# A change to a kernel

A Trainium2 kernel in raw Bass. Each change is traced through the code before it is run; then its result is given, and at the end why.

## The inputs

From the reference program:

~~~python
D_MODEL = 1024
BATCH = 1
SEQ = 512
DEPTH = 2
GRID_W = 64
CTX_LEN = 256
N_MIXERS = 4
N_MOD = 9
EPS = 1e-6
ROPE_BASE = 10000.0
Q_BLOCK = 128
NEG_INF = -1e30
D_FF = 2816
POOL_WINDOWS = (2, 4, 8, 16)
POOL_GROUPS = len(POOL_WINDOWS)
POOL_G = D_MODEL // POOL_GROUPS
DIFF_HEADS = 8
DIFF_DH = D_MODEL // (2 * DIFF_HEADS)
MLA_HEADS = 16
MLA_Q_RANK = 384
MLA_KV_RANK = 256
MLA_NOPE = 64
MLA_ROPE = 32
MLA_V = D_MODEL // MLA_HEADS
NA_HEADS = 16
NA_DH = D_MODEL // NA_HEADS
NA_KH = 8
NA_KW = 16
kernel_name = 'hybrid_interleaved_dit_ctx_prefix'
_drawn_inputs = setup_inputs
def setup_inputs(seed: int = 0) -> dict:
    key = jax.random.key(seed)
    ks = iter(jax.random.split(key, 40))
    D = D_MODEL
    def nrm(shape, s):
        return jax.random.normal(next(ks), shape, jnp.float32) * s
    def gain(shape):
        return 1.0 + nrm(shape, 0.05)
    nA, nB, nC, nD = (n_layers_of(m) for m in range(N_MIXERS))
    return {
        'x': nrm((BATCH, SEQ, D), 1.0),
        'c': nrm((BATCH, D), 1.0),
        'ctx': nrm((BATCH, CTX_LEN, D), 1.0),
        'c_ctx': nrm((D,), 1.0),
        'ada_w': nrm((DEPTH, D, N_MOD * D), 0.5 * D ** -0.5),
        'ada_b': nrm((DEPTH, N_MOD * D), 0.02),
        'norm_g': gain((DEPTH, 3, D)),
        'ffn_w_in': nrm((DEPTH, 2, D, 2 * D_FF), D ** -0.5),
        'ffn_w_out': nrm((DEPTH, 2, D_FF, D), D_FF ** -0.5),
        'pool_w': nrm((nA, POOL_GROUPS, POOL_G, POOL_G), POOL_G ** -0.5),
        'pool_b': nrm((nA, POOL_GROUPS, POOL_G), 0.02),
        'pool_scale': gain((nA, D)),
        'diff_w_qkv': nrm((nB, D, 3 * D), D ** -0.5),
        'diff_qk_g': gain((nB, 2, DIFF_DH)),
        'diff_lambda': nrm((nB, 4, DIFF_DH), 0.1),
        'diff_sub_g': gain((nB, 2 * DIFF_DH)),
        'diff_w_o': nrm((nB, D, D), D ** -0.5),
        'mla_w_dq': nrm((nC, D, MLA_Q_RANK), D ** -0.5),
        'mla_q_g': gain((nC, MLA_Q_RANK)),
        'mla_w_uq': nrm((nC, MLA_Q_RANK, MLA_HEADS * (MLA_NOPE + MLA_ROPE)), MLA_Q_RANK ** -0.5),
        'mla_w_dkv': nrm((nC, D, MLA_KV_RANK + MLA_ROPE), D ** -0.5),
        'mla_kv_g': gain((nC, MLA_KV_RANK)),
        'mla_w_ukv': nrm((nC, MLA_KV_RANK, MLA_HEADS * (MLA_NOPE + MLA_V)), MLA_KV_RANK ** -0.5),
        'mla_qk_g': gain((nC, 2, MLA_NOPE + MLA_ROPE)),
        'mla_w_o': nrm((nC, MLA_HEADS * MLA_V, D), (MLA_HEADS * MLA_V) ** -0.5),
        'na_w_qkv': nrm((nD, D, 3 * D), D ** -0.5),
        'na_qk_g': gain((nD, 2, NA_DH)),
        'na_rpb': nrm((nD, NA_HEADS, 2 * NA_KH - 1, 2 * NA_KW - 1), 0.5),
        'na_w_o': nrm((nD, D, D), D ** -0.5),
    }
def setup_inputs(seed=0):
    import zlib
    import numpy as np
    out = dict(_drawn_inputs(seed))
    spreads = {}
    factors = {'pool_b': 8.0,
     'pool_scale': 3.896,
     'diff_qk_g': 7.379,
     'diff_lambda': 3.151,
     'diff_sub_g': 5.537}
    for name, (base, spread) in spreads.items():
        noise = np.random.default_rng([zlib.crc32(name.encode()), seed]).standard_normal(out[name].shape)
        drawn = base * np.exp(spread * noise) if base else spread * noise
        out[name] = jnp.asarray(drawn.astype(out[name].dtype))
    for name, factor in factors.items():
        out[name] = (out[name] * factor).astype(out[name].dtype)
    return out
~~~

## The kernel

This version passes the check below. Parts that the changes do not touch are left out, as marked.

~~~python
from contextlib import ExitStack
import numpy as np
import concourse.bass as bass
from concourse import mybir
F32 = mybir.dt.float32
F32R = mybir.dt.float32r
BF16 = mybir.dt.bfloat16
ALU = mybir.AluOpType
ACT = mybir.ActivationFunctionType
AX = mybir.AxisListType
P = 128
D = 1024
DC = D // P
NL, NX = 512, 256
NT = NL + NX
# ... lines 16 to 25 left out
EPS = 1e-6
# ... lines 27 to 33 left out
TT = NT // P
QT = NL // P
# ... lines 36 to 78 left out
def spans(k, before, start, end, lag=1):
# ... lines 80 to 85 left out
def build(nc, x, ctx_in, c, c_ctx, ada_w, ada_b, norm_g, w_in, w_out, pool_w, pool_b, pool_scale,
          w_qkv, qk_g, lam_p, sub_g, w_o, rope, edge, ident_in, out):
    stack = ExitStack()
    with stack:
        def sb(name, shape, dt=F32, on=stack):
            return on.enter_context(nc.sbuf_tensor(name, shape, dt))
        def sem(name):
            return stack.enter_context(nc.semaphore(name))
        xT = sb("xT", [P, DC, NT])
# ... lines 95 to 107 left out
        ident = sb("ident", [P, P])
        ones = sb("ones", [P, P])
        ones_bf = sb("ones_bf", [P, 2], BF16)
        var = sb("var", [P, 2, TT])
        rms = sb("rms", [P, TT])
        par = sb("par", [P, 2, P])
# ... lines 114 to 184 left out
        xstage = sb("xstage", [P, TT, D], F32, tokens_in)
# ... lines 186 to 236 left out
        pv = stack.enter_context(nc.psum_tensor("pv", [P, 4, 512], F32))
        def ps(ch, s):
            return pu[:, ch, 0:NL] if s == 0 else pu[:, 2 + ch, 0:NX]
        def wo_banks(ch, s):
            return pv[:, ch, 0:NL]
        SEG = (slice(0, NL), slice(NL, NT))
# ... lines 243 to 252 left out
        def norm_rope(engine, step, t):
# ... lines 254 to 256 left out
            if t >= QT:
                engine.tensor_tensor(v, v, gqk[:, g:4, :], ALU.mult).then_inc(k_ctx_ready, 1)
# ... lines 259 to 269 left out
            engine.tensor_tensor(qkv[:, t, 0:2 * DV], qk_c[:], qk_s[:], ALU.add).then_inc(qk_ready, 1)
# ... lines 271 to 278 left out
        in_x = [sem(f"in_x{t}") for t in range(TT)]
# ... lines 280 to 283 left out
        par_t = sem("par_t")
        par_ready = sem("par_ready")
        cond_t = sem("cond_t")
        cs_ready = sem("cs_ready")
        xt_done = sem("xt_done")
        x_ready = sem("x_ready")
        first_in = [[sem(f"first_in{g}_{m}") for m in range(2)] for g in range(GROUPS)]
        first_done = sem("first_done")
# ... lines 292 to 295 left out
        rows_ready = sem("rows_ready")
# ... lines 297 to 299 left out
        x_squares = sem("x_squares")
# ... lines 301 to 321 left out
        var_ready = sem("var_ready")
# ... lines 323 to 393 left out
        FIRST_BANK = [pu[:, 0], pu[:, 1], pv[:, 2], pv[:, 3], pu[:, 2], pu[:, 3]]
# ... lines 395 to 401 left out
        TQ = (("q", 0, QT, pv[:, 2]), ("k", 0, QT, pv[:, 3]), ("k", QT, TT, pu[:, 1]))
        def u_banks(g, s):
            return ((pu[:, 0], pu[:, 1]), (pu[:, 2], pv[:, 3]))[g % 2] if s == 0 else ((pu[:, 0],), (pu[:, 2],))[g % 2]
        def y_bank(g, o, s):
            return (pu[:, 3, 0:NL], pv[:, 2, 0:NL])[o] if s == 0 else (pv[:, 3], pu[:, 1], pv[:, 2], pu[:, 3])[g][:, o * NX:(o + 1) * NX]
# ... lines 407 to 421 left out
        def wide_bank(i, c, s):
            r = SEG[0] if i < 5 else HALF[0]
            return pu[:, c, r] if s == 0 else pv[:, 3 - c, 0:NX] if c < 2 else pu[:, c, 0:NX]
# ... lines 425 to 432 left out
        def lat_before(i):
            return 2 * TAILS.index(i) + 2 * wide_before(i)
        def seg(i, s):
            return (SEG if i < 5 else HALF)[s]
        def mod_seg(i, s):
            return s if i < 5 else 0
        def tiles(i, s):
# ... lines 440 to 446 stand in the diff
            return sum(len(r) for r in ROWS[:g]) + ROWS[g].index(m) + 1
        def first_at(m, c_):
            return (2 * m + c_) * P
        def tail_bank(i, ch, s):
            return ps(ch, s) if i < 5 else pu[:, ch, HALF[s]]
        def wide_k(i):
            return DC if i == 5 else BLK_PARTS[WIDE.index(i) + 1][-1][1]
# ... lines 454 to 456 left out
        NORM_K = (0, 1, 2, 0, 1, 2)
        NORM_N = (NT, NT, NT, NT, NT, NL)
        FFN_N = (NT, NT, NT, NL)
# ... lines 460 to 476 left out
        s_hi = (s_part[:, 0], s_part[:, 2], s_part[:, 4], h_hi[:, 0:HK, BLK_HALF[1]])
        s_lo = (s_part[:, 1], s_part[:, 3], s_last[:], h_lo[:, 0:HK, BLK_HALF[1]])
        def sums_at(i, jj):
            return s4_f32[:, 2 * jj:2 * jj + 2, :] if i == S4 else sum_f32[:, i]
        block = stack.enter_context(nc.Block())
        @block.sync
# ... lines 483 to 499 stand in the diff
                u = ada_unit(k, n, layer)
                for b in range(2):
                    sp.wait_ge(ada_half[b], ADA_BASE[k] + n + 1)
                    sp.dma_start(ada_raw[:, b], src[:, b, :, u, :]).then_inc(ada_in[b], 16)
            def load_unit(ch, pair, dst, src):
                sp.wait_ge(split_ready[ch], pair + 1)
                sp.dma_start(dst, src).then_inc(raw_ready[ch], 16)
            def load_block(k):
                wi = w_in[k // 2, k % 2].rearrange("(k p) (u n) -> p k u n", p=P, n=P)
                wo = w_out[k // 2, k % 2].rearrange("(k p) (m n) -> p k m n", p=P, n=P)
                def quarters(g, f):
                    for ch, b in ((GATE, 0), (UP, 0), (UP, 1), (GATE, 1)):
                        sp.wait_ge(blk_free[2 * ch + b], g + 1)
                        sp.dma_start(raw_quarter(ch, b).rearrange("p (k c) -> p k c", k=HK),
# ... lines 514 to 523 left out
                for f0, kp, whole, g0 in BLK_PARTS[k]:
                    n = kp - whole
                    for ch in range(2):
                        sp.wait_ge(split_ready[ch], pair + 1)
                    with sp.Fori(0, n) as i:
                        quarters(g0 + i, f0 + whole + i)
                    for c in range(4):
                        sp.wait_ge(blk_free[c], g0 + n + 1)
                    last = f0 + kp == FC
                    with sp.Fori(0, OUT_PAIRS - int(last)) as m:
# ... lines 534 to 536 left out
                    if last:
                        for ch in range(2):
                            sp.dma_start(last_slot(FFN_NORM[k], w_raw, ch, kp).rearrange("p (k c) -> p k c", k=kp),
# ... lines 540 to 542 left out
                else:
                    for j in range(3):
                        sp.dma_start(head_raw[:, :, j * DV:(j + 1) * DV], wq[:, :, j, 0, :]).then_inc(head_in, 16)
            def load_ffn(n):
# ... lines 547 to 560 left out
                for q in range(PARTS):
# ... lines 562 to 564 left out
                    if q == 0 and ADA_COUNT[n]:
                        for f in range(int(n in (0, 1, 3)), 2):
                            in_pair(0, f, False)
                        sp.wait_ge(h_ready[1], DC * (FFN_IN[n] + 1))
                        load_granule(n, 0, 1 if n == 0 else 2)
                    for lo, hi, ada in spans(n, q * PART_PAIRS, 2 if q == 0 and ADA_COUNT[n] else 0, FP):
                        with sp.Fori(lo, hi) as f:
                            in_pair(q, f, ada)
                        if n == 3 and q == 0 and lo in LOAD_AT:
                            load_granule(3, LOAD_AT[lo], 2)
# ... lines 575 to 586 stand in the diff
            sp.dma_start(edge_sb[:], edge.rearrange("g s e -> (g s e)").partition_broadcast(P)
                          .rearrange("p (g s e) -> p g s e", g=len(WINDOWS), s=4)).then_inc(in_par2, 16)
            sp.dma_start(rope_sb[:], rope.rearrange("t p a d -> p t a d")).then_inc(in_par2, 16)
            for i in range(4):
                sp.dma_start(gqk[:, i, :], qk_g[0, i // 2].partition_broadcast(P)).then_inc(in_par2, 16)
            sp.dma_start(lam_sb[:], lam_p[0].rearrange("a d -> (a d)").partition_broadcast(P)
                          .rearrange("p (a d) -> p a d", a=4)).then_inc(in_par2, 16)
# ... lines 594 to 597 left out
            for ch in range(2):
                sp.wait_ge(unit_done[ch], PAIR_POOL + 1)
# ... lines 600 to 602 left out
            for ch in range(2):
                sp.wait_ge(split_ready[ch], PAIR_WO + 1)
            for h in range(1, HEADS):
                if h > 1:
                    sp.wait_ge(aw_split, 2 * h)
                for j in range(3):
                    sp.dma_start(aw[0][:, :, j * DV:(j + 1) * DV], wq[:, :, j, h, :]).then_inc(aw_ready, 16)
            sp.wait_ge(aw_split, 2 * HEADS)
# ... lines 611 to 614 left out
            sp.wait_ge(pv_done, HEADS)
            for ch in range(2):
                sp.dma_start(last_raw[:, ch, :].rearrange("p (k c) -> p k c", k=DC), wo[:, :, DC - 2 + ch, :]).then_inc(last_in[ch], 16)
# ... lines 618 to 620 left out
            for t in range(QT):
                sp.wait_ge(o_early, QT + t + 1)
                sp.dma_start(o[:, t, 0:EARLY], ostage[:, t, 0:EARLY]).then_inc(out_done, 16)
            for t in range(QT):
                sp.wait_ge(o_late[t % 2], t // 2 + 1)
                sp.dma_start(o[:, t, EARLY:D], ostage[:, t, EARLY:D]).then_inc(out_done, 16)
            sp.wait_ge(out_done, 16 * 2 * QT)
        @block.gpsimd
        def _(gp):
            nc.gpsimd.memset(pstage[:], 0.0).then_inc(par_z, 1)
            nc.gpsimd.memset(ones[:], 1.0).then_inc(const_ready, 1)
            nc.gpsimd.memset(eps4[:], EPS).then_inc(const_ready, 1)
# ... lines 633 to 636 left out
            nc.gpsimd.tensor_tensor(sel[:], ident[0:4, 0:2], ident[0:4, 2:4], ALU.add).then_inc(cs4_ready, 1)
            def add(i, step, r, x0, x1):
                if adds_before(i) + step:
                    gp.wait_ge(sqa_step, adds_before(i) + step)
                nc.gpsimd.tensor_tensor(sqa[:, r], x0, x1, ALU.add).then_inc(sqa_step, 1)
            def sum_chunks(i, at={}):
                n = NORM_N[i]
                if i in WIDE:
                    for m in range(1, DC - 4):
                        gp.wait_ge(sq_ready, sq_before(i) + m + 1)
                        add(i, m - 1, slice(0, n), (sqa if m > 1 else sq[:, 0, :])[:, 0:n], sq[:, m % 2, 0:n])
                    for s_ in range(2):
                        r = seg(i, s_)
                        for m in range(DC - 4, DC - 1):
                            gp.wait_ge(sq_ready, sq_before(i) + 4 * s_ + m + 1)
                            add(i, 3 * s_ + m - 1, r, sqa[:, r], sq[:, m % 2, r])
# ... lines 653 to 672 left out
            def build_windows():
# ... lines 674 to 677 left out
                nc.gpsimd.tensor_tensor(mid, mid, ident[:], ALU.add).then_inc(win_ready, 1)
                c0, c1 = 0, HELD
                for g in range(len(WINDOWS)):
# ... lines 681 to 683 left out
                    nc.gpsimd.tensor_tensor(win[:, g + 1, c0:c1], win[:, g, c0 + up:c1 + up],
                                            win[:, g, c0 - down:c1 - down], ALU.add).then_inc(win_ready, 1)
            def inv_rms_tokens(i, s_):
                t0, t1 = tiles(i, s_)
                gp.wait_ge(var_ready, 2 * i + s_ + 1)
                nc.gpsimd.tensor_tensor(rms[:, t0:t1], var[:, 1, t0:t1], nhalf[:, t0:t1], ALU.pow).then_inc(rms_ready, 1)
# ... lines 690 to 713 left out
            for w in range(2):
                gain = gqk[:, 2 * w:2 * w + 1, :].broadcast_to((P, QT, DH))
                nc.gpsimd.tensor_tensor(rope_g[:, w, :, 0, :], rope_sb[:, :, 0, :], gain, ALU.mult).then_inc(rope_ready, 1)
                gain = gqk[:, 2 * w:2 * w + 1, :].rearrange("p t (a b d) -> p t a b d", a=2, b=2)
                for b in range(2):
                    nc.gpsimd.tensor_tensor(halves(rope_g[:, w, :, 1, :])[:, :, :, b, :],
                                            halves(rope_sb[:, :, 1, :])[:, :, :, b, :],
                                            gain[:, :, :, 1 - b, :].broadcast_to((P, QT, 2, DH // 4)),
                                            ALU.mult).then_inc(rope_ready, 1)
            gp.wait_ge(rope_ready, 6)
            def inv_rms(h, t):
# ... lines 725 to 727 left out
                nc.gpsimd.tensor_tensor(ss[:, row_slot(t), g], ss[:, row_slot(t), g], eps4[:, g], ALU.add).then_inc(rr_step, 1)
# ... lines 729 to 762 left out
        def _(act):
# ... lines 764 to 798 left out
            def square(i, m, ch, chunk):
# ... lines 800 to 802 left out
                act.activation(sq[:, ch, 0:n], xT[:, chunk, 0:n], ACT.Square).then_inc(sq_ready, 1)
# ... lines 804 to 807 left out
            def square_tail(i, s_, ch):
                act.wait_ge(sqa_step, adds_before(i) + DC - 3)
                r = seg(i, s_)
                act.activation(sq[:, ch, r], xT[:, DC - 2 + ch, r], ACT.Square).then_inc(sq_ready, 1)
# ... lines 812 to 832 left out
            def wide_square(i, s_, c):
# ... lines 834 to 839 left out
                act.activation(sq[:, c % 2, r], xT[:, DC - 4 + c, r], ACT.Square).then_inc(sq_ready, 1)
# ... lines 841 to 1022 left out
            def pool_act():
                def chunks(s_, j0):
                    for j in (j0, j0 + 1):
                        norm_hi(1, s_, j)
                        act.activation(xT[:, j, SEG[s_]], xT[:, j, SEG[s_]], ACT.Identity,
                                       bias=pbia[:, s_, j:j + 1]).then_inc(bias_ready[s_], 1)
# ... lines 1029 to 1060 left out
            def take_u(g, s_):
                if g >= 2:
                    act.wait_ge(y_done, 4 * s_ + g - 1)
                for b, bank in enumerate(u_banks(g, s_)):
                    act.wait_ge(u_done, u_before(g, s_) + b + 1)
                    t0 = 2 * b + QT * s_
                    act.activation(usb[:, g % 2, t0:t0 + 2, :], bank.rearrange("p (t o) -> p t o", t=2),
                                   ACT.Copy).then_inc(u_out, 1)
            def pool_squares(g, s_):
                for ch in range(2):
# ... lines 1071 to 1074 left out
                    act.activation(sq[:, ch, SEG[s_]], xT[:, m, SEG[s_]], ACT.Square).then_inc(sq_ready, 1)
# ... lines 1076 to 1103 left out
            def weights_hi(g, i):
                for b in range(2):
                    act.wait_ge(ta_done, 2 * (QT * g + i) + b + 2)
                    act.activation(aT_hi[:, 3 * b:3 * b + 3, i * P:(i + 1) * P],
                                   pv[:, 2 + b, 0:3 * P].rearrange("p (k q) -> p k q", k=3), ACT.Copy).then_inc(ta_hi, 1)
# ... lines 1109 to 1116 left out
            def out_hi(g):
                act.wait_ge(on_ready, g + 3)
                act.activation(h_hi[:, g, 0:NL], oT[:, g, :], ACT.Copy).then_inc(onh_ready, 1)
            def attn_act(h, do_a, do_b, do_c):
# ... lines 1121 to 1156 left out
                if do_a:
                    for b, (w, t0, t1, bank) in enumerate(TQ):
                        act.wait_ge(tq_done, 3 * h + b + 1)
                        dst = qT_hi if w == "q" else kT_hi
                        act.activation(dst[:, t0 * P:t1 * P], bank[:, 0:(t1 - t0) * P], ACT.Copy).then_inc(tq_hi, 1)
                    act.activation(vs_hi[:], qkv[:, :, 2 * DV:], ACT.Copy).then_inc(v_hi, 1)
            act.dma_start(ident[:], ident_in).then_inc(in_cond, 16)
# ... lines 1164 to 1175 left out
            act.activation(cs[:], pv[:, 1, 0:2 * DC], ACT.Silu).then_inc(cs_ready, 1)
            act.wait_ge(cs_ready, 1)
# ... lines 1178 to 1180 left out
            for t in range(TT):
                act.wait_ge(in_x[t], 16)
                if t >= 2:
                    act.wait_ge(x_squares, t - 1)
                act.activation((sq, xn)[t % 2][:].rearrange("p a b -> p (a b)")[:, 0:D], xstage[:, t, :], ACT.Square,
                               accum_out=var[:, 0, t:t + 1]).then_inc(x_squares, 1)
            for ch in range(2):
                split_hi(ch, 0, DC)
            def first_w_hi(g, m):
                act.wait_ge(first_in[g][m], 16)
                if g >= 2:
                    act.wait_ge(first_done, g - 1)
                act.activation(first_hi_of(g)[:, :, m, :], first_raw[:, g, :, m, :], ACT.Copy).then_inc(first_hi, 1)
            def copy_rows(g):
                act.wait_ge(first_row, g)
                act.wait_ge(first_done, g)
                c0 = 2 * P * ROWS[g][0]
                act.activation(sqa[0:4, c0:4 * P], pv[0:4, 2, c0:4 * P], ACT.Copy).then_inc(rows_ready, 1)
            def norm_group(g):
# ... lines 1200 to 1208 stand in the diff
            norm_group(1)
            first_w_hi(3, 0)
            copy_rows(2)
            first_w_hi(3, 1)
            copy_rows(3)
            norm_group(2)
            norm_group(3)
# ... lines 1216 to 1240 left out
        def _(pe):
            def chunk(ch, j, k, x_hi, x_lo, n, banks=ps):
                hi, lo = wslot(w_hi, ch, k), wslot(w_lo, ch, k)
                for i, (w, r) in enumerate(((hi, x_hi), (hi, x_lo), (lo, x_hi))):
                    for s_ in range(2 if n == NT else 1):
                        last = pe.matmul(banks(ch, s_), w[:, j, :], r[:, SEG[s_]], start=(j == 0 and i == 0),
# ... lines 1247 to 1361 left out
            def ffn_pe(k):
                n = FFN_N[k]
                for q in range(PARTS):
# ... lines 1365 to 1383 left out
                    def out_pair(m, ada, wait_mod=0, amid=None):
# ... lines 1385 to 1479 left out
            def sums_most(i, s_):
                pe.wait_ge(sqa_step, adds_before(i) + (6 + 6 * s_ if i == POOL_NORM else 6 + 3 * s_ if i in WIDE else 6 + s_))
                for t in range(*tiles(i, s_)):
                    pe.matmul(sum_cols(s_)[:, t:t + 1], sqa[:, t * P:(t + 1) * P], ones[:, 0:1], start=True, stop=True)
            def sums_last(i, s_):
                pe.wait_ge(sq_ready, sq_before(i) + (8 + 8 * s_ if i == POOL_NORM else 8 + 4 * s_ if i in WIDE else 8 + 2 * s_))
                for t in range(*tiles(i, s_)):
# ... lines 1487 to 1489 left out
            def spread(i, s_):
                t0, t1 = tiles(i, s_)
                pe.wait_ge(rms_ready, 2 * i + s_ + 1)
                for t in range(t0, t1):
                    last = pe.matmul(pv[:, s_, (t - t0) * P:(t - t0 + 1) * P], rms[:, t:t + 1].broadcast_to((P, P)), ident[:],
                                     start=True, stop=True)
                last.then_inc(rs_done, 1)
            def first_products(g, m, cs_=(0, 1), amid=None):
                pe.wait_ge(first_in[g][m], 16)
                if g and (m == 0 or 0 in ROWS[g]):
                    pe.wait_ge(first_mod, 2 * g)
                for c_ in cs_:
                    for j in range(DC):
                        if amid and j % 2 == 0:
                            amid(DC // 2 * c_ + j // 2)
                        last = pe.matmul(pv[:, 3, first_at(m, c_):first_at(m, c_) + P].rearrange("p (n s) -> p n s", s=2),
                                         first_raw[:, g, j, m, c_ * P:(c_ + 1) * P],
                                         cs[:, j::DC].unsqueeze(1).broadcast_to((P, P // 2, 2)),
                                         start=(j == 0), stop=(j == DC - 1))
                if m == 1:
                    last.then_inc(first_done, 1)
            def first_rows(g, m):
                hi, lo = first_hi_of(g), first_view[:, g]
                pe.wait_ge(cs4_ready, 2)
                pe.wait_ge(first_lo, lo_count(g, m))
                for j in range(DC):
                    if m == 1 and j == DC // 2:
                        pe.wait_ge(first_lo_pool, g)
                    for i, w in enumerate((hi, lo)):
                        last = pe.matmul(pv[0:4, 2, 2 * m * P:2 * (m + 1) * P], cs4[:, j, :], w[:, j, m, :],
                                         start=(j == 0 and i == 0), stop=(j == DC - 1 and i == 1))
                if m == 1:
                    last.then_inc(first_row, 1)
            def first_columns(g):
                pe.wait_ge(rows_ready, g)
                pe.wait_ge(first_mod, 2 * g)
                for m in ROWS[g]:
                    for c_ in range(2):
                        last = pe.matmul(pv[:, 3, first_at(m, c_):first_at(m, c_) + 2], sqa[0:4, (2 * m + c_) * P:(2 * m + c_ + 1) * P],
                                         sel[:], start=True, stop=True)
                last.then_inc(first_done, 1)
            def first_pair():
                def chunks(js):
                    for j, ch in [(j, ch) for j in js for ch in range(2)] if DC - 1 not in js else [(j, ch) for ch in range(2) for j in js]:
                        for s_ in range(2):
                            pe.wait_ge(h_ready[s_], j + 1)
                        last = chunk(ch, j, DC, h_hi[:, j], h_lo[:, j], NT)
                        if j == DC - 1:
# ... lines 1538 to 1548 stand in the diff
                chunks((3,))
                first_rows(3, 0)
                first_rows(3, 1)
                first_columns(3)
                chunks((4,))
                chunks((5,))
                chunks((6, 7))
            def project_first():
                def tokens(s_, j):
                    pe.wait_ge(h_ready[s_], 4 * DC + j + 1)
                    for t in range(*tiles(4, s_)):
                        at = 0 if t < QT else DV
                        for i, (x_, w_) in enumerate(((h_hi, 1), (h_hi, 2), (h_lo, 1))):
# ... lines 1562 to 1580 left out
            def project(h, t, j0=0, j1=DC, ahead=False):
# ... lines 1582 to 1584 left out
                for j in range(j0, j1):
                    if t == 0 and j % (DC // 2) == 0:
                        pe.wait_ge(aw_split, 2 * h + 1 + j // (DC // 2))
                    for i, (x_, w_) in enumerate(((h_hi, 1), (h_hi, 2), (h_lo, 1))):
                        last = pe.matmul(pv[:, t % 2, at:3 * DV], x_[:, j, t * P:(t + 1) * P], aw[w_][:, j, at:],
# ... lines 1590 to 1608 left out
            def turn_weights(g, i):
                pe.wait_ge(a_ready, QT * g + i + 3)
                for b in range(2):
                    pe.wait_ge(ta_split, 2 * (QT * g + i) + b + 1)
                    for k in range(3):
                        last = pe.transpose(pv[:, 2 + b, k * P:(k + 1) * P], a[:, (3 * b + k) * P:(3 * b + k + 1) * P], ident[:])
# ... lines 1615 to 1710 left out
            def mix_out(g, s_):
# ... lines 1712 to 1716 left out
                t0, t1 = tiles(1, s_)
                for o in range(2):
                    for t in range(t0, t1):
                        lo, hi = HALO * (t == t0), BAND - HALO * (t == t1 - 1)
                        at = (t - t0) * P - HALO + lo
                        band = (band_ends[:, 0, g] if t == t0 else band_ends[:, 1, g] if t == t1 - 1 else
                                win[:, g + 1, HALO:HALO + BAND])
                        last = pe.matmul(y_bank(g, o, s_)[:, at:at + hi - lo], usb[:, g % 2, t, o * P:(o + 1) * P],
                                         band,
                                         start=(t == t0), stop=(t == t1 - 1), skip_group_check=True)
                        if s_ == 1 and g % 2 == 0 and o == 0 and t == t0:
# ... lines 1728 to 1755 left out
                spread(POOL_NORM, 0)
                mix_out(3, 1)
            pe.sem_inc(ors_done, 1)
            for ch in range(2):
                pe.sem_inc(unit_done[ch], 1)
            pe.sem_inc(ta_done, 1)
            pe.sem_inc(ada_red, 1)
# ... lines 1763 to 1788 stand in the diff
            block_pe(2)
            project_first()
            for j0 in (0, DC // 2):
                for t in range(2):
                    project(1, t, j0, j0 + DC // 2, True)
            turn_qk(0)
            attn_pe(1, True, True, False, 2)
# ... lines 1796 to 1804 left out
            for ch in range(2):
                unit(ch, PAIR_WO + 1, DC, lambda j: h_hi[:, j], lambda j: h_lo[:, j], NL)
# ... lines 1807 to 1809 left out
        def _(dve):
# ... lines 1811 to 1822 left out
            def half_granule(k, n, b):
                c = ADA_BASE[k] + n
                dve.wait_ge(ada_in[b], 16 * (c + 1))
                for i in range(DC // 2):
# ... lines 1827 to 1830 left out
                    for s_ in range(2):
                        w = cs[:, s_ * DC + j:s_ * DC + j + 1]
                        if j == 0:
                            last = dve.tensor_scalar(ada_acc[:, s_, :], ada_raw[:, b, i, :], w, None, ALU.mult)
                        else:
                            last = dve.scalar_tensor_tensor(ada_acc[:, s_, :], ada_raw[:, b, i, :], w, ada_acc[:, s_, :],
                                                            ALU.mult, ALU.add)
# ... lines 1838 to 1882 left out
            def block_u(g, o, p, bank, held, which):
# ... lines 1884 to 1886 left out
                dve.tensor_tensor(o, bank[:, 0:HN], held, ALU.add).then_inc(blk_u, 1)
            def block_c21(g):
                block_u(g, sil[:, BLK_HALF[1]], P4, pu[:, 3], u_held[:, 0], U2)
                dve.tensor_tensor(prod[:, BLK_HALF[1]], u_held[:, 1], p_held[:, 1], ALU.add).then_inc(blk_u, 1)
            def block_prod(g, half):
# ... lines 1892 to 1894 left out
                dve.tensor_tensor(prod[:, r], prod[:, r], sil[:, r], ALU.mult).then_inc(blk_prod, 1)
# ... lines 1896 to 2037 left out
            def ffn_dve(k, nxt):
                n, gk = FFN_N[k], 2 * (k % 2)
                for q in range(PARTS):
# ... lines 2041 to 2052 left out
                    if k == 0 and q == 0:
# ... lines 2054 to 2057 left out
                        dve.tensor_tensor(lam_sb[:, 0::2, :], lam_sb[:, 0::2, :], lam_sb[:, 1::2, :], ALU.mult).then_inc(lam_step, 1)
                        dve.wait_ge(lam_step, 1)
                        dve.tensor_reduce(lam_s[:, 0:2], lam_sb[:, 0::2, :], AX.X, ALU.add).then_inc(lam_step, 1)
# ... lines 2061 to 2081 left out
            def tail_chunk(i, s_, ch):
# ... lines 2083 to 2088 left out
                dve.scalar_tensor_tensor(xT[:, m, r], tail_bank(i, ch, s_), gate[:, gk, gs, m:m + 1], xT[:, m, r], ALU.mult,
                                         ALU.add).then_inc(tail_add if s_ == 0 else psum_used[ch], 1)
            def wide_chunk(i, s_, c):
# ... lines 2092 to 2096 left out
                dve.scalar_tensor_tensor(xT[:, m, r], wide_bank(i, c, s_), gate[:, gk, gs, m:m + 1], xT[:, m, r], ALU.mult,
                                         ALU.add).then_inc(psum_used[c % 2] if s_ else tail_add, 1)
# ... lines 2099 to 2107 left out
            def norm_rms(i, s_):
                t0, t1 = tiles(i, s_)
                n = 2 * (i - 1) + s_ + 1
                dve.wait_ge(var_done, n)
                dve.tensor_scalar(var[:, 0, t0:t1], sum_cols(s_)[:, t0:t1], 1.0 / D, EPS, ALU.mult, ALU.add).then_inc(var_part, 1)
                dve.wait_ge(var_part, n)
                dve.scalar_tensor_tensor(var[:, 1, t0:t1], sum_cols(s_)[:, TT + t0:TT + t1], 1.0 / D, var[:, 0, t0:t1], ALU.mult,
                                         ALU.add).then_inc(var_ready, 1)
            def norm_scale(i, s_, j):
                k, r, ms = NORM_K[i], seg(i, s_), mod_seg(i, s_)
# ... lines 2118 to 2121 left out
                dve.scalar_tensor_tensor(xn[:, j % 2, r], xT[:, j, r], amul[:, k, ms, j:j + 1], pv[:, s_, 0:r.stop - r.start],
                                         ALU.mult, ALU.mult).then_inc(xn_ready[s_], 1)
            def norm_lo(i, s_, j):
                r, ms, sh = seg(i, s_), mod_seg(i, s_), 3 * NORM_K[i] * DC + j
                dve.wait_ge(hhi_ready[s_], DC * i + j + 1)
                dve.scalar_tensor_tensor(h_lo[:, j, r], xn[:, j % 2, r], mod[:, ms, sh:sh + 1], h_hi[:, j, r].bitcast(F32),
                                         ALU.add, ALU.subtract).then_inc(h_ready[s_], 1)
# ... lines 2129 to 2137 left out
            def first_w_lo(g, m):
                dve.wait_ge(first_hi, lo_count(g, m))
                r = slice(0, DC // 2 if m else DC)
                dve.tensor_tensor(first_view[:, g, r, m, :], first_raw[:, g, r, m, :], first_hi_of(g)[:, r, m, :].bitcast(F32),
                                  ALU.subtract).then_inc(first_lo, 1)
            def first_mods(g):
# ... lines 2144 to 2152 left out
                dve.scalar_tensor_tensor(amul[:, 0, :, 2 * g:2 * g + 2], mod[:, :, DC + 2 * g:DC + 2 * g + 2], 1.0,
                                         par[:, 0:1, c0:c0 + 2].broadcast_to((P, 2, 2)), ALU.add, ALU.mult).then_inc(first_mod, 1)
                dve.wait_ge(first_mod, 2 * g + 2)
            def add_group(g, s_):
                dve.wait_ge(y_done, 4 * s_ + g + 1)
                for o in range(2):
                    m = 2 * g + o
                    dve.wait_ge(bias_ready[s_], m + 1)
                    dve.scalar_tensor_tensor(xT[:, m, SEG[s_]], y_bank(g, o, s_), pscl[:, s_, m:m + 1], xT[:, m, SEG[s_]],
                                             ALU.mult, ALU.add).then_inc(pt_ready, 1)
            def make_bands():
# ... lines 2164 to 2168 left out
                for g, w in enumerate(WINDOWS):
                    for e_, c0, p0 in ((0, 2 * HALO, 0), (1, HALO, P)):
                        c1 = c0 + P + HALO
                        dve.scalar_tensor_tensor(band_ends[:, e_, g], win[:, 0, c0:c1], -float(w), win[:, g + 1, c0:c1],
                                                 ALU.mult, ALU.add).then_inc(mod_step, 1)
# ... lines 2174 to 2178 left out
                    dve.scalar_tensor_tensor(win[:, g + 1, HALO:HALO + BAND], win[:, 0, HALO:HALO + BAND], -float(w),
                                             win[:, g + 1, HALO:HALO + BAND], ALU.mult, ALU.add).then_inc(band_ready, 1)
# ... lines 2181 to 2231 left out
            def sum_squares(h, t):
# ... lines 2233 to 2237 left out
                dve.tensor_reduce(ss[:, row_slot(t), g:4], qk_sq[:, t % 2, g * DH:2 * DV].rearrange("p (g d) -> p g d", d=DH),
                                  AX.X, ALU.add).then_inc(ss_ready, 1)
            def row_max(step, g, i):
                for c in range(2):
# ... lines 2242 to 2245 left out
                    dve.tensor_scalar(nm[:, i % 2, c:c + 1], mx[:, c:c + 1], -DH ** -0.5, None, ALU.mult).then_inc(nm_ready, 1)
# ... lines 2247 to 2252 left out
            def combine(step, g, i):
# ... lines 2254 to 2258 left out
                dve.scalar_tensor_tensor(a[:], e[:, i % 2, 1, :], rz[:, 1:2], e[:, i % 2, 0, :], ALU.mult,
                                         ALU.add).then_inc(a_ready, 1)
# ... lines 2261 to 2266 left out
            def out_var(g):
                dve.wait_ge(ostat_done, g + 1)
                dve.scalar_tensor_tensor(ovar[:], pu[:, 3, 0:QT], 1.0 / DV, ez[:], ALU.mult, ALU.add).then_inc(ovar_ready, 1)
# ... lines 2270 to 2274 left out
            def out_norm(g):
                dve.wait_ge(ors_done, g + 2)
                o = oT[:, bass.ds(g, 1), :].rearrange("p o q -> p (o q)")
                dve.scalar_tensor_tensor(o, o, subg[:], pu[:, 2, :], ALU.mult, ALU.mult).then_inc(on_ready, 1)
            def out_lo(g):
                dve.wait_ge(onh_ready, g + 1)
                dve.tensor_tensor(h_lo[:, g, 0:NL], oT[:, g, :], h_hi[:, g, 0:NL].bitcast(F32), ALU.subtract).then_inc(on_split, 1)
            rope_link = Steps(dve, rope_step, 0)
            def attn_dve(h, do_a, do_b, do_c):
# ... lines 2284 to 2321 left out
                if do_a:
                    for b, (w, t0, t1, bank) in enumerate(TQ):
                        dve.wait_ge(tq_hi, 3 * h + b + 1)
                        lo, hi = (qT_lo, qT_hi) if w == "q" else (kT_lo, kT_hi)
                        dve.tensor_tensor(lo[:, t0 * P:t1 * P], bank[:, 0:(t1 - t0) * P],
                                          hi[:, t0 * P:t1 * P].bitcast(F32), ALU.subtract).then_inc(tq_split, 1)
# ... lines 2328 to 2335 left out
            dve.sem_inc(ada_step, 1)
            dve.sem_inc(part_ready, 1)
            dve.sem_inc(act_ready, 1)
            dve.sem_inc(a_ready, 2)
            dve.sem_inc(ta_split, 2)
            dve.sem_inc(on_ready, 2)
            dve.sem_inc(qk_step, A_STEPS - (TT - QT))
# ... lines 2343 to 2363 stand in the diff
                    for s_ in range(2):
                        norm_scale(0, s_, j)
                for j in (2 * g, 2 * g + 1):
                    for s_ in range(2):
                        norm_lo(0, s_, j)
                for g_, m in FIRST_LO[g]:
                    first_w_lo(g_, m)
# ... lines 2371 to 2377 left out
            for s_ in range(2):
                last = dve.tensor_tensor(pscl[:, s_, :], gate[:, 1, s_, :], par[:, 0, C_POOL_S:C_POOL_S + DC], ALU.mult)
            mod_link(last)
            for s_ in range(2):
                last = dve.tensor_tensor(pbia[:, s_, :], pscl[:, s_, :], par[:, 1, C_POOL_B:C_POOL_B + DC], ALU.mult)
            mod_link(last)
            for g, w in enumerate(WINDOWS):
                for s_ in range(2):
                    last = dve.tensor_scalar(pscl[:, s_, 2 * g:2 * g + 2], pscl[:, s_, 2 * g:2 * g + 2], 1.0 / w, None, ALU.mult)
# ... lines 2387 to 2389 left out
            dve.tensor_scalar(subg[:], par[:, 1, C_SUB_G:C_SUB_G + 1], 1.0 - LAM_INIT, None, ALU.mult)
# ... lines 2391 to 2405 left out
            dve.tensor_scalar(nlam[:], nlam[:], -LAM_INIT, None, ALU.add).then_inc(lam_step, 1)
# ... lines 2407 to 2418 left out
            for m in range(2):
                for ch in range(2):
                    add_out(ch, PAIR_WO + m, slice(2 * m + ch, 2 * m + ch + 1), 1, NL, ps if m else wo_banks)
# ... lines 2422 to 2462 left out
~~~

## The check

Each version is built for the chip and then run in the instruction-level simulator with its race detector on. The run must end, and the outputs must be finite and agree with the reference within bounds. A version can fail by a data race, a semaphore race, a deadlock, NaN or inf, wrong values, a read of memory that it has not written, or a refusal by the build. The simulator fills memory that was never written with NaN and refuses most reads of bytes that still belong to an earlier tile. The race detector takes semaphore waits and drains, with what follows from them, as order. Queue order serves between TensorE's matmuls and transposes, except in the row-tile case below; on another engine it does not order a compute instruction's write after an earlier compute instruction's read, whatever the distance. It also counts as data races, when nothing orders them, two engines on one PSUM bank and 32-partition quadrant, reads included; two matmuls from different row tiles of one tiling mode into one bank and quadrant; and two Pool instructions in which different Q7 cores both read or both write the same 16 partitions, the cores being counted from each operand's start partition. A wait on an engine's compute instruction covers its earlier compute instructions. Most reads of SBUF or PSUM bytes last written under another tensor's name are refused, padding included.

## Change 1, to the kernel above

~~~diff
--- before.py
+++ after.py
@@ -440,7 +440,7 @@
             return ((0, QT), (QT, TT))[s] if i < 5 else ((0, QT // 2), (QT // 2, QT))[s]
         def sum_cols(s):
             return pv[:, s, s * NX:s * NX + 2 * TT]
-        ROWS = ((), (0, 1), (0, 1), (0, 1))
+        ROWS = ((), (1,), (0, 1), (0, 1))
         def first_hi_of(g):
             return first_hi1[:] if g == 1 else first_view[:, g - 2]
         def lo_count(g, m):
@@ -483,17 +483,18 @@
         def _(sp):
             xr = x.rearrange("b (t p) d -> p (b t) d", p=P)
             cr = ctx_in.rearrange("b (t p) d -> p (b t) d", p=P)
-            for t in range(TT):
-                sp.dma_start(xstage[:, t, :], xr[:, t] if t < QT else cr[:, t - QT]).then_inc(in_x[t], 16)
             first = ada_w[0].rearrange("(k p) (m n) -> p k m n", p=P, m=N_MOD)
+            def load_x(t0, t1):
+                for t in range(t0, t1):
+                    sp.dma_start(xstage[:, t, :], xr[:, t] if t < QT else cr[:, t - QT]).then_inc(in_x[t], 16)
             wq = w_qkv[0].rearrange("(k p) (j h c) -> p k j h c", p=P, j=3, h=HEADS)
             def load_next(n):
                 src = w_in[n // 2, n % 2].rearrange("(k p) (u n) -> p k u n", p=P, n=P)
                 for ch in range(2):
                     sp.dma_start(next_raw[:, ch, :].rearrange("p (k c) -> p k c", k=DC),
                                  src[:, :, ch * FC, :]).then_inc(next_in[ch], 16)
-            def load_first(g):
-                for m in range(2):
+            def load_first(g, ms=(0, 1)):
+                for m in ms:
                     sp.dma_start(first_raw[:, g, :, m, :], first[:, :, m, 2 * g * P:2 * (g + 1) * P]).then_inc(first_in[g][m], 16)
             def load_granule(k, n, layer):
                 src = ada_w[layer - 1].rearrange("(b k p) (u n) -> p b k u n", p=P, b=2, n=ADA_COLS)
@@ -575,12 +576,15 @@
                     for lo, hi, ada in spans(n, q * PART_PAIRS + FP, 0, OUT_PAIRS):
                         with sp.Fori(lo, hi) as m:
                             out_pair(q, m, ada)
-            load_first(0)
+            load_first(0, (0,))
+            load_x(0, QT)
+            load_first(0, (1,))
+            load_x(QT, TT)
             for ch in range(2):
                 load_unit(ch, 0, wslot(w_raw, ch, DC),
                           w_in[0, 0].rearrange("(k p) (u n) -> p k u n", p=P, n=P)[:, :, ch * FC, :])
             load_first(1)
-            sp.wait_ge(xt_done, DC)
+            sp.wait_ge(xt_done, 2 * DC)
             sp.wait_ge(x_squares, TT)
             load_first(2)
             load_first(3)
@@ -1200,9 +1204,8 @@
                 for j in (2 * g, 2 * g + 1):
                     for s_ in range(2):
                         norm_hi(0, s_, j)
-            first_w_hi(1, 0)
+            norm_group(0)
             first_w_hi(1, 1)
-            norm_group(0)
             first_w_hi(2, 0)
             first_w_hi(2, 1)
             copy_rows(1)
@@ -1538,11 +1541,10 @@
                             last.then_inc(unit_done[ch], 1)
                 for ch in range(2):
                     pe.wait_ge(split_ready[ch], 2)
-                chunks((0,))
+                chunks((0, 1))
                 first_rows(1, 1)
-                chunks((1,))
+                first_rows(2, 0)
                 first_columns(1)
-                first_rows(2, 0)
                 first_rows(2, 1)
                 chunks((2,))
                 first_columns(2)
@@ -1763,26 +1765,29 @@
             pe.wait_ge(in_cond, N_COND * 16)
             pe.transpose(pv[:, 1, 0:2 * DC], cstage[:], ident[0:2 * DC, 0:2 * DC]).then_inc(cond_t, 1)
             pe.wait_ge(const_ready, 4)
-            for j in range(DC):
-                if j >= 2:
-                    pe.wait_ge(x_ready, j - 1)
-                for t in range(TT):
+            def turn_x(s_, j):
+                n = DC * s_ + j
+                if n >= 2:
+                    pe.wait_ge(x_ready, n - 1)
+                for t in range(*tiles(0, s_)):
                     if j == 0:
                         pe.wait_ge(in_x[t], 16)
-                    o = ps(j % 2, 0)[:, t * P:(t + 1) * P] if t < QT else ps(j % 2, 1)[:, (t - QT) * P:(t - QT + 1) * P]
-                    last = pe.transpose(o, xstage[:, t, j * P:(j + 1) * P], ident[:])
+                    t_ = t - QT * s_
+                    last = pe.transpose(ps(j % 2, s_)[:, t_ * P:(t_ + 1) * P], xstage[:, t, j * P:(j + 1) * P], ident[:])
                 last.then_inc(xt_done, 1)
+            pe.wait_ge(cs_ready, 1)
+            first_products(0, 0)
+            for j in range(DC):
+                turn_x(0, j)
             pe.wait_ge(in_par, N_PAR * 16)
             for t in range(2):
                 last = pe.transpose(pv[:, 0, t * P:(t + 1) * P], pstage[:, t, :], ident[:])
             last.then_inc(par_t, 1)
-            pe.wait_ge(cs_ready, 1)
-            for m in range(2):
-                first_products(0, m)
+            first_products(0, 1, amid=lambda j: turn_x(1, j))
             pe.wait_ge(par_ready, 1)
             for s_ in range(2):
                 spread(0, s_)
-            first_rows(1, 0)
+            first_products(1, 0)
             ffn_pe(0)
             pool_pe()
             ffn_pe(1)
@@ -2343,21 +2348,20 @@
             dve.wait_ge(cs4_hi, 1)
             cs_ = cs[:].rearrange("p (s j) -> p j s", s=2)
             dve.tensor_tensor(cs4[:, :, 2:4], cs_, cs4[:, :, 0:2].bitcast(F32), ALU.subtract).then_inc(cs4_ready, 1)
-            for j in range(DC):
-                if j == DC - 2:
-                    dve.wait_ge(x_squares, TT)
-                    for s_ in range(2):
-                        t0, t1 = tiles(0, s_)
-                        dve.tensor_scalar(var[:, 1, t0:t1], var[:, 0, t0:t1], 1.0 / D, EPS, ALU.mult, ALU.add).then_inc(var_ready, 1)
-                dve.wait_ge(xt_done, j + 1)
-                dve.tensor_copy(xT[:, j, 0:NL], ps(j % 2, 0))
-                dve.tensor_copy(xT[:, j, NL:NT], ps(j % 2, 1)).then_inc(x_ready, 1)
-            dve.wait_ge(par_t, 1)
-            dve.tensor_copy(par[:], pv[:, 0, 0:2 * P].rearrange("p (t c) -> p t c", t=2)).then_inc(par_ready, 1)
+            for s_ in range(2):
+                for j in range(DC):
+                    dve.wait_ge(xt_done, DC * s_ + j + 1)
+                    dve.tensor_copy(xT[:, j, SEG[s_]], ps(j % 2, s_)).then_inc(x_ready, 1)
+                    if s_ == 0 and j == DC - 1:
+                        dve.wait_ge(par_t, 1)
+                        dve.tensor_copy(par[:], pv[:, 0, 0:2 * P].rearrange("p (t c) -> p t c", t=2)).then_inc(par_ready, 1)
+            dve.wait_ge(x_squares, TT)
+            for s_ in range(2):
+                t0, t1 = tiles(0, s_)
+                dve.tensor_scalar(var[:, 1, t0:t1], var[:, 0, t0:t1], 1.0 / D, EPS, ALU.mult, ALU.add).then_inc(var_ready, 1)
             dve.wait_ge(par_ready, 1)
             for ch in range(2):
                 split_lo(ch, 0, DC)
-            first_w_lo(1, 0)
             for g in range(GROUPS):
                 first_mods(g)
                 for j in (2 * g, 2 * g + 1):
~~~

### Trace

1. The diff, hunk by hunk.
 - `ROWS[1]` goes from `(0, 1)` to `(1,)`. This touches `lo_count`, `copy_rows` and `first_columns`.
 - SP: `load_x` is a new helper, and `load_first(g, ms)` gains the argument `ms`. The first loads are interleaved, and the wait becomes `xt_done >= 2 * DC`.
 - ACT: `first_w_hi(1, 0)` is gone and `norm_group(0)` precedes `first_w_hi(1, 1)`.
 - PE `first_pair`: the order is now `chunks((0, 1))`, `first_rows(1, 1)`, `first_rows(2, 0)`, `first_columns(1)`, `first_rows(2, 1)`.
 - PE start: the transposes go by segment through `turn_x` (banks `pu[0..3]`), the second segment inside `first_products(0, 1)`. `first_rows(1, 0)` becomes `first_products(1, 0)` (bank `pv[3]`).
 - DVE: the copies go by segment, the `par` copy sits between them, `var` comes after, and `first_w_lo(1, 0)` is gone.

2. Counts from `ROWS`. `lo_count` gives (1,1)=1, (2,0)=2, (2,1)=3, (3,0)=4, (3,1)=5. ACT issues `first_w_hi` in the order (1,1), (2,0), (2,1), (3,0), (3,1), so `first_hi` reaches 1 to 5 in step. The table `FIRST_LO` and the Pool's half of the split are left out, so their order and constants cannot be checked.

3. Does `turn_x` keep its two-deep banks? n = 8*s_ + j. For n=0 and 1 there is no wait, and banks pu[0], pu[1] are fresh. For n=2, `x_ready >= 1` means the copy of n=0 is done. For n=8, `x_ready >= 7`, and bank pu[2] is fresh. For n=10, `x_ready >= 9` is the copy of n=8 from pu[2]. For n=15, `x_ready >= 14` is the copy of n=13 from pu[3]. DVE waits `xt_done >= DC * s_ + j + 1`, which is 1 to 16. Each bank holds one live piece.

4. Are all eight second-segment pieces issued? `amid(DC // 2 * c_ + j // 2)` at j=0,2,4,6 gives 0 to 3 for c_=0 and 4 to 7 for c_=1. The transposes start in pu[2] and pu[3], the product chain in pv[3], so no start flag clears the open chain's bits.

5. Can the `par` copy block? After x_ready=8 DVE waits `par_t >= 1`. PE issues those transposes after `turn_x(0, 7)` and before n=8, and they need only `in_par`. At n=9 PE wants x_ready 8, already given. At n=10 it wants 9, which follows the `par` copy; that has what it needs. No cycle. `spread` writes pv[0] only after `par_ready >= 1`, so the bank read is over.

6. `xstage` reuse: `load_first(2)` waits for `xt_done >= 16` and `x_squares >= TT`, which covers all transposes (16 increments) and all squares. The raised constant matches.

7. `first_products(0, 0)` reads `cs` after `cs_ready >= 1` and raw weights after `first_in[0][0] >= 16`. One `then_inc(..., 16)` per (g, m) is kept, so the split load does not double it.

8. `first_products(1, 0)` writes pv[3] columns 0:256. It waits `first_mod >= 2`, which `first_mods(0)` reaches at the top of DVE's group 0. That group needs the spread, earlier than this product on PE, and stands behind the splits on DVE. The reads are `first_raw[:, 1, :, 0]`, while `first_w_lo(1, 1)` writes the m=1 part only. `first_hi_of(3)` overwrites group 1 after `first_done >= 2`, given by `first_columns(1)`, later than this product on PE. Closed by that wait.

9. Group 1's columns: `copy_rows(1)` has c0 = 2*128*1 = 256 and copies `pv[0:4, 2, 256:512]` to `sqa[0:4, 256:512]`. `first_rows(1, 1)` writes exactly these columns. `first_columns(1)` takes m=1 only: sqa 256:384 and 384:512, into pv[3] at 256 and 384. Columns 0:256 hold the direct products. The values are complete, with no unwritten sqa read.

10. The moved `first_rows(2, 0)`. It writes `pv[0:4, 2, 0:256]`, in bank pv[2], quadrant 0. Immediately before it `first_rows(1, 1)` increments `first_row` to 1. ACT's `copy_rows(1)` waits `first_row >= 1` and `first_done >= 1`, then reads `pv[0:4, 2, 256:512]`, in the same bank and quadrant. What holds PE back from the bank until that read is over? Before the change `first_columns(1)` stood between, with `pe.wait_ge(rows_ready, g)`, and `rows_ready` is incremented by the copy. Now that wait comes after `first_rows(2, 0)`.

11. Does another wait order the pair? `first_rows` has `cs4_ready >= 2`, long met, and `first_lo >= lo_count(2, 0)` = 2. The pool wait applies to m == 1 only. The second `first_lo` comes from DVE's `first_w_lo(2, 0)`, which waits `first_hi >= 2`. ACT gives that in `first_w_hi(2, 0)`, before `copy_rows(1)` on its queue. An increment before the copy proves nothing about the copy. Disjoint columns do not help: the Trainium skill's PSUM page says a TensorE write and a ScalarE read of one bank and quadrant collide at any address.

12. Could DVE's position supply the order? That depends on which `FIRST_LO` entry holds (2,0). With it in entry 0, DVE runs it before `first_mods(1)`, and nothing waits on the copy: the bank race stands. With it in entry 1, DVE must first pass `first_mods(1)`, whose pv[3] data for group 1 is complete only with `first_columns(1)`. PE would then hold `first_rows(2, 0)` on first_lo 2, `first_columns(1)` behind it, and DVE waiting on that: a cycle. The wait inside `first_mods` is in left-out lines. Neither placement gives an order that saves the read.

13. Which is likelier? Between `first_rows(2, 0)` and `first_rows(2, 1)` the diff keeps `first_columns(1)`, which suits a list whose entry 0 ends with (2,0), following (1,1). ACT also produces hi(2,0) before `copy_rows(1)`, with no dependence on group 1. The race reading is favoured.

14. The rest of `first_pair`. `first_rows(2, 1)` comes after `first_columns(1)`'s wait on `rows_ready >= 1`, hence safe. `chunks((0, 1))` needs h_ready 1 and 2, from norm group 0 on DVE, which runs before anything from `first_rows(1, 1)`. `norm_group(0)` before `first_w_hi(1, 1)` on ACT needs spread and mods of group 0 and the DVE work ahead of them. None blocks.

15. Forecast. The new start-up order, the counts and the group 1 products hold. The fault lies in `first_rows(2, 0)`, moved ahead of the `rows_ready` wait: a TensorE write into bank pv[2], quadrant 0, unordered with `copy_rows(1)` on ScalarE. A data race reported as a PSUM bank conflict should come first. A deadlock is the alternative if the unseen `FIRST_LO` places (2,0) in group 1.

Verdict before the run: it fails with a data race (chance of passing: 6 in 100).

### Result

The version failed with a data race.

~~~text
PsumBankConflict: PSUM bank conflict (core 0): Activation READ(pv) and the earlier PE WRITE(pv) both use PSUM bank 6, partitions 0-31, and nothing orders them: the earlier instruction is PE instruction #161 and engine Activation is only synchronized with PE instructions through #145.
Prior Instruction I-4785 :  PE Matmult out=[dt.float32@pv_set+1024:[[2048, 4], [1, 256]]] in=[dt.float32r@first_view_set+11776:[[16384, 128], [1, 256]], dt.float32r@cs4_set+28:[[32, 128], [1, 4]]] start_tensor_calc=False stop_tensor_calc=True tile_size=(128, 32) tile_position=(0, 0) 
Current Instruction I-1704 : ACT Activation wait:S[first_done]>=1 out=[dt.float32@sqa_set+256:[[768, 4], [1, 256]]] in=[dt.float32@pv_set+1280:[[2048, 4], [1, 256]], 0, 1, 0] func=ActivationFunctionType.Copy  update:S[rows_ready]++1
~~~

## Trying a fix

Step 10 found it. PE #161 is the last matmul of `first_rows(2, 0)` (pv+1024, first_view+11776: j=7, m=0). ACT's `copy_rows(1)` reads pv+1280, synchronized only through #145. Restoring that call after `first_columns(1)` supplies the `rows_ready` wait.

~~~diff
--- before.py
+++ after.py
@@ -1544,6 +1544,6 @@
                 chunks((0, 1))
                 first_rows(1, 1)
+                first_columns(1)
                 first_rows(2, 0)
-                first_columns(1)
                 first_rows(2, 1)
                 chunks((2,))
~~~

The `rows_ready` wait in `first_columns(1)` now precedes both halves of group 2, so bank pv[2] is free of the copy. This also removes the possible cycle through `first_mods(1)`. No count or space changes. The later groups already keep this order. The remaining risk is a second fault in the new start-up order, such as left-out Pool constants or an alias, that the conflict hid. Chance of passing: 85 in 100.

The patched version passed the check.

The pass confirms that the restored order closes the reported conflict and that the check finds no second fault behind it; the patched version was not run on a chip. It cures the fault: `first_columns(1)` again brings its `rows_ready` wait ahead of the next write to the bank. Given up is the early `first_rows(2, 0)`, which could overlap the copy; the rest of the change stays.

## Why change 1 failed

A TensorE write and a ScalarE read of one PSUM bank and quadrant need an order between them even at disjoint columns; the message and the Trainium skill's PSUM page both say so. Before the change, `pe.wait_ge(rows_ready, g)` in `first_columns(1)` stood between `first_rows(1, 1)` and `first_rows(2, 0)` and gave that order. On a chip, accesses that overlap would mean `PSUM_COLLISION` and wrong data read (not run).

The trace in hindsight. The forecast was right, by the true cause. Step 10 decided it: it names bank `pv[2]`, quadrant 0, and the `rows_ready` wait that comes too late. Step 11 holds as well: `first_lo` gives no substitute.

Steps 12 and 13 rested on the left-out `FIRST_LO`. The failing run settles their question: PE got through the `first_lo` wait of `first_rows(2, 0)` before `first_columns(1)`, so the cycle did not occur. In the patched version `first_columns(1)` precedes `first_rows(2, 0)`, which rules that cycle out. Its pass also supports steps 3 to 9 on the start-up order, which the patch leaves alone, as far as the check reaches.

To carry over. When a TensorE write is moved earlier in a queue, list the waits of each call that it overtakes. If one of them was the only proof that another engine had finished reading the same PSUM bank and quadrant, disjoint columns do not replace it.
